# A change to a kernel

A Trainium2 kernel in raw Bass. Each change is traced through the code before it is run; then its result is given, and at the end why.

## The inputs

From the reference program:

~~~python
D_MODEL = 1024
BATCH = 1
SEQ = 512
DEPTH = 1
N_META = 16
BLOCK_Q = 128
RMS_EPS = 1e-6
MLA_HEADS = 16
MLA_Q_RANK = 256
MLA_KV_RANK = 128
MLA_NOPE_DIM = 64
MLA_ROPE_DIM = 32
MLA_V_DIM = 64
MLA_WIDTH = MLA_HEADS * MLA_V_DIM
MLA_SCALE = 1.0 / math.sqrt(MLA_NOPE_DIM + MLA_ROPE_DIM)
ROPE_THETA = 10000.0
FOX_HEADS = 16
FOX_HEAD_DIM = 64
FOX_WIDTH = FOX_HEADS * FOX_HEAD_DIM
FOX_SCALE = 1.0 / math.sqrt(FOX_HEAD_DIM)
IN_SPLITS = (MLA_Q_RANK, MLA_KV_RANK, MLA_ROPE_DIM, MLA_WIDTH,
             FOX_WIDTH, FOX_WIDTH, FOX_WIDTH, FOX_HEADS, FOX_WIDTH,
             D_MODEL, D_MODEL)
IN_WIDTH = sum(IN_SPLITS)
DEPTH_2 = 2
EPS = 1e-6
CONV_WIDTH = 3
A_HEADS = 8
A_HEAD_DIM = 64
A_WIDTH = A_HEADS * A_HEAD_DIM
POOL_WINDOWS = (2, 4, 8, 16)
B_GROUPS = len(POOL_WINDOWS)
B_GROUP_DIM = 128
B_WIDTH = B_GROUPS * B_GROUP_DIM
EVEN_IN = 3 * A_WIDTH + B_WIDTH
EVEN_MIX = A_WIDTH + B_WIDTH
CHUNK = 128
C_HEADS = 8
C_HEAD_DIM = 128
C_WIDTH = C_HEADS * C_HEAD_DIM
def setup_inputs(seed=0):
    out = dict(first_inputs(seed))
    for name, value in second_inputs(seed + 1).items():
        if name != "x":
            out[name + "_2"] = value
    return out
def setup_inputs(seed=0):
    import zlib
    import numpy as np
    out = dict(_drawn_inputs(seed))
    spreads = {}
    factors = {'sgu_norm_2': 4.754, 'b_spatial_2': 3.314, 'b_conv_ffn_2': 6.063}
    for name, (base, spread) in spreads.items():
        noise = np.random.default_rng([zlib.crc32(name.encode()), seed]).standard_normal(out[name].shape)
        drawn = base * np.exp(spread * noise) if base else spread * noise
        out[name] = __import__('jax').numpy.asarray(drawn.astype(out[name].dtype))
    for name, factor in factors.items():
        out[name] = (out[name] * factor).astype(out[name].dtype)
    return out
~~~

## The kernel

This version passes the check below. Parts that the changes do not touch are left out, as marked.

~~~python
from contextlib import ExitStack
import math
import numpy as np
import concourse.bass as bass
from concourse import mybir
F32 = mybir.dt.float32
F32R = mybir.dt.float32r
BF16 = mybir.dt.bfloat16
ACT = mybir.ActivationFunctionType
ALU = mybir.AluOpType
AX = mybir.AxisListType
P = 128
D = 1024
KT = D // P
SEQ = 512
META = 16
LEN = SEQ + META
HALF = LEN // 2
NQ = SEQ // P
EPS = 1e-6
# ... lines 21 to 26 left out
MLA_SCALE = 1.0 / math.sqrt(NOPE + ROPE)
# ... lines 28 to 30 left out
W_CQ = 0
W_CKV = W_CQ + Q_RANK
W_KPE = W_CKV + KV_RANK
W_ZM = W_KPE + ROPE
W_FQ = W_ZM + D
W_FK = W_FQ + D
W_FV = W_FK + D
W_F = W_FV + D
W_ZF = W_F + HEADS
W_GA = W_ZF + D
W_GB = W_GA + D
GROUPS = 4
DFF = 2816
FT = DFF // P
# ... lines 45 to 47 left out
VEC_ROWS = (("pre_g", 8), ("q_g", 2), ("kv_g", 1), ("post_g", 8), ("mix_g", 16), ("ffn_g", 16),
            ("pool_scale", 4), ("sgu_g", 8), ("conv_a", 12), ("final_g", 8))
FFN_ROWS = 4 * FT
# ... lines 51 to 54 left out
def vec_column(name, k=0):
    at = 0
    for n, rows in VEC_ROWS:
# ... lines 58 to 61 left out
N_VEC = sum(r for _, r in VEC_ROWS)
def plan_units():
    kinds, first = [], {}
    def phase(name, *ks):
        first[name] = len(kinds)
        kinds.extend(ks)
# ... lines 68 to 86 left out
KINDS, FIRST = plan_units()
def hybrid_blocks_kernel(nc, a, rope_t, consts, out):
    forget_dram = nc.dram_tensor("forget_rows", [HEADS, 2, LEN], F32, kind="Internal").ap()
    with ExitStack() as ctx:
# ... lines 91 to 93 left out
        def sem(name):
            if name not in sems:
                sems[name] = ctx.enter_context(nc.semaphore(name))
            return sems[name]
        ps = ctx.enter_context(nc.psum_tensor("ps", [P, 8 * 512], F32))
        def bank(b, lo=0, hi=512, rows=slice(0, P)):
            return ps[rows, b * 512 + lo:b * 512 + hi]
# ... lines 101 to 105 left out
        tmp = sb("tmp", [P, 5120])
# ... lines 107 to 110 left out
        vec = sb("vec", [P, N_VEC + 2 * FFN_ROWS])
        st = sb("stats", [P, 64])
        ident = cst[:, 0:128]
# ... lines 114 to 136 left out
        vs_r, at = view(ra, at, NQ, 2, D)
        ws_r = [view(ra, at + 2 * D * t, 2, D)[0] for t in range(NQ - 1)] + [view(ra, (KT - 2) * 2 * SEQ, 2, D)[0]]
        a_r, _ = view(ra, 0, FT, 2, SEQ)
        prob, at = view(tmp, 0, 2, LEN)
        v_f, _ = view(tmp, at, 1, LEN)
        rot, at = view(tmp, at, 1, SEQ)
        rt, at = view(tmp, at, 1, SEQ)
        prob_m, at = view(tmp, at, NQ, P)
        rope_s, at = view(tmp, at, 2, LEN)
        rbc, at = view(tmp, 0, 1, SEQ)
        acc, at = view(tmp, at, 1, SEQ)
        sq, at = view(tmp, at, 2, SEQ)
        rest = at
        sig, _ = view(tmp, rest, 4, SEQ)
        gpad, at = view(tmp, rest, 2, 516)
        cnv, at = view(tmp, at, 2, SEQ)
        hid, at = view(tmp, at, 1, SEQ)
        cpad, at = view(tmp, rest, 1, 516)
        ecv, at = view(tmp, at, 1, SEQ)
        zpad, at = view(tmp, at, 3, 8 + SEQ)
        wst, at = view(tmp, rest, 1, D)
        bbc, at = view(tmp, at, 1, D)
        odt, at = view(tmp, at, 2, SEQ)
        y_out = [tmp[:, lo:lo + D] for lo in (rest, rest + D, rest + 2 * D, 0)]
        x_again = [tmp[:, rest + D * b:rest + D * (b + 1)] for b in (2, 0, 1, 2)]
        y_bufs = [odt[:, 0, :], odt[:, 1, :], wst[:, 0, 0:SEQ], wst[:, 0, SEQ:D]]
        h = big[:, 0:KT, :]
        m2 = big[:, KT:16, :]
        ssx, rsx = st[:, 0:5], st[:, 5:10]
# ... lines 166 to 169 left out
        sd = st[:, 58:63]
        cqd, cqr = st[:, 10:14], st[:, 14:18]
        HI, LO = 0, 1
        PASSES = ((HI, HI), (HI, LO), (LO, HI))
        def vcol(name, k=0):
            c = vec_column(name) + k
            return vec[:, c:c + 1] if isinstance(k, int) else vec[:, bass.ds(c, 1)]
        def ffn_vec(layer, row, f):
            c = N_VEC + layer * FFN_ROWS + row * FT + f
            return vec[:, c:c + 1] if isinstance(f, int) else vec[:, bass.ds(c, 1)]
# ... lines 180 to 192 left out
        def w_load(sp, c, parts, i=0, k=0):
            if c >= 2 or k:
                sp.wait_ge(sem("w_lo"), num(c, i, k) - 1)
            for dst, src in parts:
                sp.dma_start(dst(raw[:, c % 2, :]), src).then_inc(sem(f"w_load{c % 2}"), 16)
# ... lines 198 to 218 left out
        def w_hi(act, c, i=0, k=0, kind=None):
# ... lines 220 to 223 left out
            act.wait_ge(sem(f"w_load{c % 2}"), 32 * (c // 2 + 1) + (i * (32 * half) if k else 0))
            if c >= 2:
                act.wait_ge(sem("w_used"), num(c, i, k) - 1)
            pieces = split_pairs(kind, raw[:, c % 2, :], wsp[:, c % 2, HI, :])
            for n, (src, dst) in enumerate(pieces):
                ins = act.copy(dst, src)
            ins.then_inc(sem("w_hi"), 1)
        def w_lo(dve, c, i=0, k=0, kind=None):
# ... lines 232 to 234 left out
            dve.wait_ge(sem("w_hi"), num(c, i, k) + 1)
# ... lines 236 to 240 left out
        def w_ready(pe, c, i=0, k=0):
            pe.wait_ge(sem("w_lo"), num(c, i, k) + 1)
        def w_tile(c, part, k, width=P):
            return wsp[:, c % 2, part, k * P:k * P + width]
        def panel(dram, col, rows=KT, row0=0):
            halves = [(rows // 2, rows), (0, rows // 2)]
            out_ = []
            for lo, hi in halves:
                src = dram[(row0 + lo) * P:(row0 + hi) * P, bass.ds(col, P)] if not isinstance(col, int) \
                    else dram[(row0 + lo) * P:(row0 + hi) * P, col:col + P]
                out_.append((lambda r, lo=lo, hi=hi: r[:, lo * P:hi * P].rearrange("p (k n) -> p k n", k=hi - lo),
                             src.rearrange("(k p) n -> p k n", p=P)))
            return out_
        def product(pe, out_ap, c, moving, ks=range(KT), start=True, stop=True, n0=0, ready=None):
            last = None
            total = [(k, ws, ms) for k in ks for ws, ms in PASSES]
            for n, (k, ws, ms) in enumerate(total):
                if ready and n % len(PASSES) == 0:
                    ready(k)
                last = pe.matmul(out_ap, w_tile(c, ws, k - n0), moving(k, ms),
                                 start=start and n == 0, stop=stop and n == len(total) - 1,
                                 skip_group_check=True)
            return last
        def u_real(k, part):
            return u[:, k, part, META:LEN]
        PRO = FIRST["pro"]
# ... lines 267 to 272 stand in the diff
        ksq = bigf[:, 0:3 * LEN].rearrange("p (t n) -> p t n", t=3)
        dg = bigf[:, 4 * LEN:5 * LEN]
        ckv_n = bigf[:, 3 * LEN:4 * LEN]
        kn = bigf[:, 5 * LEN:7 * LEN].rearrange("p (t n) -> p t n", t=2)
# ... lines 277 to 279 left out
        junk2 = bigf[:, 6 * D + 6 * P:7 * D + 6 * P]
# ... lines 281 to 285 left out
        def dma_x(sp):
            for t in range(NQ):
                sp.dma_start(nat[:, t, :], a["x"][0, t * P:(t + 1) * P, :]).then_inc(sem(f"x_in{t}"), 16)
                if t == 0:
# ... lines 290 to 297 stand in the diff
                       "final_g": a["final_norm_2"].rearrange("(a n) -> a n", a=1)}[name]
                sp.dma_start(stage[rows:rows + n, 0, :], src.rearrange("a (k p) -> (a k) p", p=P)) \
                    .then_inc(sem("vec_in"), 16)
                rows += n
            for layer in range(2):
                sp.dma_start(stage[0:3 * FT, 1 + layer, :],
                             a["conv_ffn_2"][layer].rearrange("a (k p) -> (a k) p", p=P)).then_inc(sem("vec_in"), 16)
                sp.dma_start(stage[3 * FT:4 * FT, 1 + layer, :],
                             a["b_conv_ffn_2"][layer:layer + 1].rearrange("a (k p) -> (a k) p", p=P)) \
                    .then_inc(sem("vec_in"), 16)
        def dma_rope(sp):
            sp.dma_start(fbias, a["fox_forget_b"].rearrange("a h -> h a"), allow_slow_non_contiguous=True) \
                .then_inc(sem("rope_in"), 16)
# ... lines 311 to 347 stand in the diff
                act.activation(u[:, k, HI, META:LEN], bank(k), ACT.Copy, scale=vcol("pre_g", k)) \
                    .then_inc(sem("u_hi"), 1)
                if k == 5:
                    w_hi(act, PRO + 1)
            act.copy(ident_b[:], ident).then_inc(sem("cst_r"), 1)
            act.copy(mask_b[:], cst[:, 128:256]).then_inc(sem("cst_r"), 1)
            w_hi(act, PRO + 2)
# ... lines 355 to 357 left out
            act.activation(fe, fe, ACT.Exp, scale=-1.0).then_inc(sem("f_act"), 1)
            act.wait_ge(sem("f_act"), 2)
            act.activation(fe, fe, ACT.Ln, bias=1.0).then_inc(sem("f_act"), 1)
            w_hi(act, PRO + 3)
            act.activation(ksq[:, 0, 0:SEQ], bank(2), ACT.Square).then_inc(sem("c_sq"), 1)
# ... lines 363 to 367 left out
            act.activation(cqr[:, 0:1], rsx[:, 0:1], ACT.Sqrt)
            act.wait_ge(sem("w_used"), PRO + 3)
            act.activation(ksq[:, 1, 0:SEQ], bank(3), ACT.Square).then_inc(sem("c_sq"), 1)
            w_hi(act, PRO + 4)
# ... lines 372 to 374 left out
            act.activation(cqd, bank(6, 0, NQ), ACT.Sqrt, scale=1.0 / (Q_RANK * MLA_SCALE ** 2),
                           bias=EPS / MLA_SCALE ** 2).then_inc(sem("c_sd"), 1)
# ... lines 377 to 381 left out
            act.wait_ge(sem("w_used"), PRO + 4)
            for half in range(2):
                ins = act.activation(ksq[:, 2, half * HALF:(half + 1) * HALF], bank(4 + half, 0, HALF), ACT.Square)
            ins.then_inc(sem("c_sq"), 1)
            w_hi(act, PRO + 5)
            act.wait_ge(sem("c_sum"), 2)
            act.activation(sd, bank(7, 0, 5), ACT.Sqrt, scale=1.0 / KV_RANK, bias=EPS).then_inc(sem("c_sd"), 1)
# ... lines 389 to 394 left out
        def pool_prologue(pool):
            pool.memset(ones[:], 1.0).then_inc(sem("ones"), 1)
            pool.memset(v_t.bitcast(F32), 0.0)
            pool.memset(v_m.bitcast(F32), 0.0).then_inc(sem("pads"), 1)
            pool.wait_ge(sem("pads"), 1)
            for n, rows in enumerate((q_t, k_t, q_t, k_t)):
                pool.memset(rows[64:96, 1 + 2 * (n // 2)].bitcast(F32), 0.0).then_inc(sem("rope_pads"), 1)
# ... lines 402 to 408 stand in the diff
                if c == PRO + 4:
                    pool_forget(pool)
# ... lines 411 to 420 stand in the diff
                dve.reciprocal(rsx[rows, t:t + 1], sd[rows, t:t + 1]).then_inc(sem("x_rs"), 1)
                dve.wait_ge(sem("x_rs"), n + 1)
# ... lines 423 to 440 stand in the diff
            dve.tensor_tensor(u[:, :, LO, 0:META], mt, u[:, :, HI, 0:META], ALU.subtract).then_inc(sem("u_lo"), 1)
            for k in range(KT):
                dve.wait_ge(sem("u_hi"), k + 2)
                dve.scalar_tensor_tensor(out=u[:, k, LO, META:LEN], in0=bank(k), scalar=vcol("pre_g", k),
                                         in1=u[:, k, HI, META:LEN], op0=ALU.mult, op1=ALU.subtract) \
                    .then_inc(sem("u_lo"), 1)
            halves = [(b, slice(half * HALF, (half + 1) * HALF)) for half, b in enumerate((0, 1))]
            dve.wait_ge(sem("w_used"), PRO + 1)
            dve.wait_ge(sem("rope_in"), 48)
            for b, cols in halves:
                ins = dve.tensor_scalar(fx[:, cols], bank(b, 0, HALF, rows=slice(0, HEADS)), fbias, None, ALU.add)
            ins.then_inc(sem("f_x"), 1)
            for s in range(2):
                for b, cols in halves:
                    ins = dve.tensor_tensor(kro[64:96, s, cols], bank(b, 0, HALF, rows=slice(32 + 32 * s, 64 + 32 * s)),
                                            rope_s[64:96, s, cols], ALU.mult)
            ins.then_inc(sem("kpe_t"), 1)
            dve.wait_ge(sem("kpe_t"), 1)
# ... lines 459 to 464 stand in the diff
            dve.wait_ge(sem("f_dve"), 1)
            dve.wait_ge(sem("ones"), 1)
            dve.tensor_tensor_scan(fx, ones[0:HEADS, 0:1].to_broadcast([HEADS, LEN]), fm, 0.0, ALU.mult, ALU.add) \
                .then_inc(sem("f_dve"), 1)
# ... lines 469 to 476 left out
            dve.tensor_tensor(dg[:, 0:SEQ].rearrange("p (t n) -> p t n", t=NQ),
                              ident.rearrange("p (a n) -> p a n", a=1).to_broadcast([P, NQ, P]),
                              cqr.rearrange("p (t a) -> p t a", a=1).to_broadcast([P, NQ, P]), ALU.mult) \
                .then_inc(sem("c_dg"), 1)
# ... lines 481 to 486 stand in the diff
            for t in range(2):
                dve.wait_ge(sem("c_hi"), 1 + t)
                dve.tensor_tensor(cq_r[:, t, LO, :], kn[:, t, 0:SEQ], cq_r[:, t, HI, :], ALU.subtract) \
                    .then_inc(sem("c_lo"), 1)
            dve.wait_ge(sem("c_sd"), 2)
            dve.reciprocal(rsx, sd).then_inc(sem("c_rs"), 1)
            dve.wait_ge(sem("c_rs"), 2)
            dve.tensor_tensor(dg[:, 0:SEQ].rearrange("p (t n) -> p t n", t=NQ),
                              ident.rearrange("p (a n) -> p a n", a=1).to_broadcast([P, NQ, P]),
                              rsx[:, 0:NQ].rearrange("p (t a) -> p t a", a=1).to_broadcast([P, NQ, P]), ALU.mult)
            dve.tensor_scalar(dg[:, SEQ:LEN], ident[:, P - META:P], rsx[:, 4:5], None, ALU.mult) \
                .then_inc(sem("c_dg"), 1)
            dve.wait_ge(sem("c_rb"), 2)
            for half in range(2):
                cols = slice(half * HALF, (half + 1) * HALF)
                ins = dve.scalar_tensor_tensor(out=ckv_n[:, cols], in0=bank(4 + half, 0, HALF), scalar=vcol("kv_g"),
                                               in1=ksq[:, 2, cols], op0=ALU.mult, op1=ALU.mult)
            ins.then_inc(sem("c_n"), 1)
# ... lines 505 to 547 stand in the diff
            pe.wait_ge(sem("c_sq"), 2)
            for t in range(NQ):
                for k in range(2):
                    ins = pe.matmul(bank(6, t, t + 1), ksq[:, k, t * P:(t + 1) * P], ones[:, 0:1],
                                    start=k == 0, stop=k == 1)
# ... lines 553 to 558 stand in the diff
            pe.wait_ge(sem("c_rb"), 1)
            for t in range(5):
                lo = t * P if t < NQ else LEN - P
                ins = pe.matmul(bank(7, t, t + 1), ksq[:, 2, lo:lo + P], ones[:, 0:1], start=True, stop=True)
# ... lines 563 to 575 left out
        def scored(b):
            i = b % NQ
            if i < NQ - 1:
                return bank(B_S + i % 2, 0, META + n_real(b))
            return ps[:, B_S * 512:(B_S + 2) * 512].rearrange("p (a n) -> p a n", a=2)[:, :, 0:HALF]
        def probs(b):
            i = b % NQ
            if i < NQ - 1:
                return prob[:, b % 2, 0:META + n_real(b)]
# ... lines 585 to 587 left out
        def pe_scores(pe, pr, b, fox, par, turn):
# ... lines 589 to 612 left out
            if i < NQ - 1:
                n = META + n_real(b)
                for m, (qs, ks) in enumerate(PASSES):
                    pe.matmul(bank(B_S + i % 2, 0, n), q_i[qs], k_t[rows, slot, ks, 0:n], start=m == 0, stop=False,
# ... lines 617 to 619 left out
            else:
                for half in range(2):
                    for m, (qs, ks) in enumerate(PASSES):
                        pe.matmul(bank(B_S + half, 0, HALF), q_i[qs], k_t[rows, slot, ks, half * HALF:(half + 1) * HALF],
# ... lines 624 to 627 left out
        def pe_transposes(pe, pr, b):
# ... lines 629 to 631 left out
            for j in range(b % NQ + 1):
                ins = pe.transpose(bank(B_T, j * P, (j + 1) * P),
                                   prob[:, b % 2, META + j * P:META + (j + 1) * P], ident)
            ins.then_inc(sem("transposed"), 1)
        def pe_transposes_meta(pe, pr):
            pe.wait_ge(sem("pm_copied"), 8 * pr + 8)
            for i in range(NQ):
                ins = pe.transpose(bank(B_S + 1, i * P, (i + 1) * P), prob_m[:, i, :], ident)
# ... lines 640 to 642 left out
        def pe_values(pe, pr, par, hh, blocks=range(NQ)):
# ... lines 644 to 648 left out
            for j in blocks:
                for n, (vs, pp) in enumerate(PASSES):
# ... lines 651 to 653 left out
            if hh == 1:
                pe.wait_ge(sem("pm_split"), pr + 1)
                for n, (vs, pp) in enumerate(PASSES):
# ... lines 657 to 659 left out
        def mla_q(pe, b, c, tile):
            for n, (k, ws, ms) in enumerate([(k, ws, ms) for k in range(2) for ws, ms in PASSES]):
                g = 2 * k + tile
                ins = pe.matmul(bank(b), wsp[:, c % 2, ws, g * P:(g + 1) * P], cq_r[:, k, ms, :],
# ... lines 664 to 667 left out
        def products_mla(pe, s, c, kk=0, i=0):
            later = not (isinstance(s, int) and s == 0)
            qkv, zm, zf = mla_units(s, c)
            def k_and_meta():
                if later:
                    w_ready(pe, qkv, i, kk)
# ... lines 674 to 679 left out
                for n, (ws, ms) in enumerate(PASSES):
                    for half in range(2):
                        pe.matmul(bank(2 + half, 0, HALF), wk[ws], ckv_r[:, ms, half * HALF:(half + 1) * HALF],
                                  start=n == 0, stop=n == 2)
                for n, (ws, ms) in enumerate(PASSES):
                    ins = pe.matmul(bank(B_META, V_META, V_META + P), ckv_r[:, ms, 0:P], wv[ws],
                                    start=n == 0, stop=n == 2)
                ins.then_inc(sem("k_done"), 1)
            def q_rope():
                if not later:
                    w_ready(pe, qkv)
# ... lines 691 to 695 left out
            def v():
                pe.wait_ge(sem("rotating"), s + 1)
                wv = [wsp[:, qkv % 2, part, 640:768] for part in range(2)]
                for t in range(NQ):
                    for n, (ws, ms) in enumerate(PASSES):
                        ins = pe.matmul(bank(1, t * P, (t + 1) * P), ckv_r[:, ms, META + t * P:META + (t + 1) * P],
                                        wv[ws], start=n == 0, stop=n == 2)
                ins.then_inc(sem("w_used"), 1)
            def z(b, c, ks):
                if ks[0] == 0:
                    w_ready(pe, c, i, kk)
# ... lines 707 to 710 left out
                ins = product(pe, bank(b), c, u_real, ks, start=ks[0] == 0, stop=ks[-1] == KT - 1)
                if ks[-1] == KT - 1:
                    ins.then_inc(sem("w_used"), 1)
            def z_mla(*ks):
                z(2, zm, ks)
            def z_fox(*ks):
                z(0, zf, ks)
# ... lines 718 to 729 left out
        def products_fox(pe, s, c, kk=0, i=0):
            def feature(j, k):
                if k == 0:
                    w_ready(pe, c + j, i, kk)
# ... lines 734 to 743 left out
                if j == 0:
                    ins = product(pe, bank(1), c, u_real, (k,), start=k == 0, stop=k == KT - 1)
                else:
                    banks = ((0, 3), (2, 1))[j - 1]
                    for n, (ws, ms) in enumerate(PASSES):
                        for half, b in enumerate(banks):
                            ins = pe.matmul(bank(b, 0, HALF), w_tile(c + j, ws, k),
                                            u[:, k, ms, half * HALF:(half + 1) * HALF],
# ... lines 752 to 754 left out
                    ins.then_inc(sem("w_used"), 1)
# ... lines 756 to 759 left out
        def products_gates(pe):
            def part(b):
                j, q = divmod(b, 4)
                if q == 0:
                    w_ready(pe, MIX + j)
                if b == 0:
                    pe.wait_ge(sem("k_split"), STEPS)
                ins = product(pe, bank(j), MIX + j, u_real, (2 * q, 2 * q + 1), start=q == 0, stop=q == 3)
                if q == 3:
                    ins.then_inc(sem("w_used"), 1)
            return [lambda b=b: part(b) for b in range(8)]
        def fox_v_transposes(pe, s):
            pe.wait_ge(sem("v_copied"), s - PAIRS + 1)
            for t in range(NQ):
                pe.transpose(bank(2, t * P, (t + 1) * P), v_f[:, 0, META + t * P:META + (t + 1) * P], ident)
            pe.transpose(bank(B_META, V_META, V_META + P, rows=slice(0, META)), v_f[:, 0, 0:META], ident) \
# ... lines 776 to 799 left out
        def act_exp(act, pr, b):
# ... lines 801 to 804 left out
            act.activation(probs(b), scored(b), ACT.Exp, bias=neg[:, b:b + 1], accum_out=rs[:, b:b + 1]) \
# ... lines 806 to 820 left out
            act.wait_ge(sem("w_used"), num(c, i, kk) + 1)
# ... lines 822 to 829 left out
        def k_pieces(gemm, par):
            slot = 2 * par
            banks = (2, 3) if gemm == "mla" else (0, 3)
            return [(bank(b, 0, HALF, rows=slice(64 * hh, 64 * hh + 64)), k_t[0:HD, slot + hh],
                     slice(half * HALF, (half + 1) * HALF)) for half, b in enumerate(banks) for hh in range(2)]
        def v_pieces(part, gemm, par):
# ... lines 836 to 838 left out
            for hh in range(2):
                out_.append((bank(B_META, V_META + 64 * hh, V_META + 64 * hh + 64, rows=slice(0, META)),
                             v_m[32 * hh:32 * hh + META, par, part, 64 * hh:64 * hh + 64]))
# ... lines 842 to 845 left out
        def act_q(act, s, c, gemm, par, kk=0, i=0):
# ... lines 847 to 849 left out
                act.wait_ge(sem("w_used"), num(c, i, kk) + 1)
            old_scores_done(act, s)
            for src, dst in q_pieces(gemm, par):
                ins = act.copy(dst[:, HI, :], src) if gemm == "mla" else \
                    act.activation(dst[:, HI, :], src, ACT.Copy, scale=FOX_SCALE)
# ... lines 855 to 866 left out
                act.wait_ge(sem("w_used"), num(c + 1, i, kk) + 1)
# ... lines 868 to 872 left out
            act.wait_ge(sem("w_used"), num(c + 2, i, kk) + 1)
# ... lines 874 to 885 left out
                act.wait_ge(sem("w_used"), num(mla_units(s, c)[0], i, kk) + 1)
# ... lines 887 to 893 left out
        O_ORDER = EARLY_O + tuple(t for t in range(16) if t not in EARLY_O)
# ... lines 895 to 904 left out
        def act_first(act, c, nxt):
            act_z(act, 0, 6, c)
            w_hi(act, c + 2)
# ... lines 908 to 911 left out
            w_hi(act, nxt)
            act_z(act, PAIRS, 7, c + 2)
        def act_step(act, s, attn, gemm, par, c, kk=0, i=0, nxt=None):
# ... lines 915 to 918 left out
            for b in range(8):
                act_exp(act, pr, b)
                if gemm == "gates":
                    if b in (0, 5):
                        w_hi(act, MIX + (1 if b == 0 else 2))
# ... lines 924 to 1211 left out
        def pe_mix(pe):
            def body(n, first, last):
                for j in range(2 if first else 0, 4):
# ... lines 1215 to 1223 left out
                    ks = [t for t in O_ORDER if t < KT] if first and j == 2 else range(KT)
                    product(pe, bank(j), c, moving, ks, ready=ready).then_inc(sem("w_used"), 1)
            loop(pe, KT, body)
        def act_mix(act):
            act.wait_ge(sem("gated"), STEPS)
            o_split_hi(act, O_ORDER[len(EARLY_O):])
            def body(n, first, last):
                for j in range(2):
                    act.wait_ge(sem("w_used"), MIX + j + 1 + 4 * n)
# ... lines 1233 to 1237 left out
                if last:
                    for k in range(KT - 1):
                        act.wait_ge(sem("mixed"), k + 1)
                        act.copy(u[:, k, HI, META:LEN], h[:, k, :]).then_inc(sem("mr_hi"), 1)
                act.wait_ge(sem("w_used"), MIX + 3 + 4 * n)
                w_hi(act, MIX + 4, n, 4, "full")
                act.wait_ge(sem("w_used"), MIX + 4 + 4 * n)
                w_hi(act, MIX + 5, n, 4, "full")
                if last:
                    act.wait_ge(sem("mixed"), KT)
                    act.copy(u[:, KT - 1, HI, META:LEN], h[:, KT - 1, :]).then_inc(sem("mr_hi"), 1)
# ... lines 1249 to 1254 left out
        def dve_mix(dve):
            dve.wait_ge(sem("w_lo"), MIX + 4)
            o_split_lo(dve, O_ORDER[len(EARLY_O):])
            def body(n, first, last):
# ... lines 1259 to 1265 left out
                    dve.wait_ge(sem("w_used"), MIX + j + 3 + 4 * n)
# ... lines 1267 to 1273 left out
                dve.tensor_tensor(dst, s2, s3, ALU.add).then_inc(sem("mixed"), 1)
# ... lines 1275 to 1297 left out
                            .then_inc(sem("w_used"), 1)
# ... lines 1299 to 1305 left out
                                .then_inc(sem("w_used"), 1)
# ... lines 1307 to 1310 left out
        def load_residual(sp, name, dram, after_first=None):
# ... lines 1312 to 1324 left out
        def act_residual(act, name, gain, tag):
            c0, per = FIRST[name], res_units(name)
            def body(i, first, last):
                for j in range(2):
                    for m in range(per):
                        c = c0 + per * j + m
                        act.wait_ge(sem("w_used"), num(c, i, 2 * per) + 1)
# ... lines 1332 to 1341 left out
                    if gain:
                        hn = h[:, idx(n), :]
                        dst = u[:, n, HI, META:LEN] if isinstance(n, int) else u[:, bass.ds(n, 1), HI, META:LEN]
                        act.activation(dst, hn, ACT.Copy, scale=vcol(*gain_at(gain, n))).then_inc(sem("hs_hi"), 1)
                    sqj = sq[:, j, :] if isinstance(n, int) else sq[:, j:j + 1, :]
                    act.activation(sqj, h[:, idx(n), :], ACT.Square).then_inc(sem("squared"), 1)
# ... lines 1348 to 1350 left out
        def dve_residual(dve, name, gain, tag):
            c0, per = FIRST[name], res_units(name)
            def body(i, first, last):
                for j in range(2):
# ... lines 1355 to 1361 left out
                    dve.wait_ge(sem("w_used"), num(c0 + per * j + per - 1, i, 2 * per) + 1)
                    hn = h[:, idx(n), :]
                    b = bank(j) if isinstance(n, int) else bank(j).rearrange("p (a n) -> p a n", a=1)
                    dve.tensor_tensor(hn, b, hn, ALU.add).then_inc(sem("h_tile"), 1)
# ... lines 1366 to 1411 left out
        def act_stats(act, tag, bc=True, tok=False):
            act.wait_ge(sem("summed"), norms_done(tag))
            if tok:
                act.activation(sstok, bank(6, 0, NQ), ACT.Sqrt, scale=1.0 / D, bias=EPS).then_inc(sem("rms_tok"), 1)
            if bc:
                act.activation(rbc[:, 0, :], bank(7), ACT.Sqrt, scale=1.0 / D, bias=EPS).then_inc(sem("rms"), 1)
# ... lines 1418 to 1435 left out
        def pe_out(pe):
            for n in range(KT):
# ... lines 1438 to 1443 left out
                        .then_inc(sem("w_used"), 1)
                else:
                    product(pe, bank(n % 4), OUT + n, u_real, range(KT - 1), stop=False)
                    pe_token_sums(pe, "out", 6, False)
                    product(pe, bank(n % 4), OUT + n, u_real, (KT - 1,), start=False).then_inc(sem("w_used"), 1)
# ... lines 1449 to 1462 left out
        def act_out(act):
            act.activation(rtok[:, 0:1], ones[:, 0:1], ACT.Sqrt)
            for n in range(KT):
                act.wait_ge(sem("w_used"), OUT + n + 1)
                if n >= 2:
                    act.wait_ge(sem("acc_done"), n - 1)
                act.activation(sq[:, n % 2, :], bank(n % 4), ACT.Square).then_inc(sem("squared"), 1)
# ... lines 1470 to 1476 left out
            act.activation(sstok, bank(6, 0, NQ), ACT.Sqrt, scale=1.0 / D, bias=EPS).then_inc(sem("rms"), 1)
# ... lines 1478 to 1480 left out
            for n in range(KT):
# ... lines 1482 to 1486 left out
                act.activation(sq[:, n % 2, :], h[:, n, :], ACT.Square).then_inc(sem("squared"), 1)
        POOL_SCALED = (1, 3, 5)
        def dve_out(dve):
# ... lines 1490 to 1501 left out
            def scale(n):
                scaled[n] = len(scaled) + 1
                dve.tensor_tensor(m2[:, n, :], m2[:, n, :], bank(7), ALU.mult).then_inc(sem("res"), 1)
            def add(n):
# ... lines 1506 to 1509 left out
                dve.scalar_tensor_tensor(out=h[:, n, :], in0=m2[:, n, :], scalar=vcol("post_g", n),
                                         in1=h[:, n, :], op0=ALU.mult, op1=ALU.add).then_inc(sem("h_tile"), 1)
# ... lines 1512 to 1558 left out
        def pe_even(pe):
# ... lines 1560 to 1567 left out
                        ins.then_inc(sem("w_used"), 1)
# ... lines 1569 to 1576 left out
            product(pe, bank(2), EZ + 2, u_real, range(4, KT), start=False).then_inc(sem("w_used"), 1)
            w_ready(pe, EZ + 3)
            product(pe, bank(3), EZ + 3, u_real).then_inc(sem("w_used"), 1)
            for g in range(GROUPS):
                for j in range(3):
# ... lines 1582 to 1587 left out
                    product(pe, bank(4 + j), conv_unit(g) + j, u_real).then_inc(sem("w_used"), 1)
# ... lines 1589 to 1596 left out
        def act_even(act):
# ... lines 1598 to 1612 left out
            act.activation(sstok, bank(6, 0, NQ), ACT.Sqrt, scale=1.0 / D, bias=EPS).then_inc(sem("rms"), 1)
# ... lines 1614 to 1636 left out
                    act.wait_ge(sem("w_used"), POOL + 1)
# ... lines 1638 to 1663 left out
                dve.wait_ge(sem("w_used"), EZ + g + 1)
# ... lines 1665 to 1686 left out
                dve.wait_ge(sem("w_used"), conv_unit(g) + 1)
# ... lines 1688 to 1692 left out
                dve.wait_ge(sem("w_used"), conv_unit(g) + 2)
# ... lines 1694 to 1701 left out
                dve.wait_ge(sem("w_used"), conv_unit(g) + 3)
# ... lines 1703 to 1765 left out
        def pe_ffn(pe, layer, tag):
            c0 = FIRST[("ffn", layer)]
            def body(i, first, last):
                for j in range(4):
# ... lines 1770 to 1772 left out
                    if not first:
                        f = 2 * i + j // 2
                        pe.wait_ge(sem("ffn_g_read" if j % 2 == 0 else "ffn_a_done"), FT * layer + f - 1)
                    product(pe, bank(j), c0 + j, u_real, ready=h_ready(pe, tag) if first and j == 0 else None) \
                        .then_inc(sem("w_used"), 1)
# ... lines 1778 to 1780 left out
        def act_ffn(act, layer, tag):
            c0 = FIRST[("ffn", layer)]
            act_stats(act, tag)
            act.wait_ge(sem("ffn_gz"), layer + 1)
            def body(i, first, last):
                for j in range(2):
                    f = 2 * i + j
                    c = c0 + 2 * j
                    act.wait_ge(sem("w_used"), num(c, i, 4) + 1)
                    w_hi(act, c + 2 + i * 4) if last and j else w_hi(act, c + 2, i, 4, "full")
                    act.wait_ge(sem("ffn_g_read"), FT * layer + f + 1)
                    if not first:
                        act.wait_ge(sem("ffn_a_done"), FT * layer + f - 1)
                    act.activation(cnv[:, j, :], gpad[:, j, 0:SEQ], ACT.Copy, scale=ffn_vec(layer, 0, f)) \
                        .then_inc(sem("ffn_tap"), 1)
                    act.wait_ge(sem("ffn_conv"), 2 * FT * layer + 2 * f + 2)
                    act.activation(cnv[:, j, :], cnv[:, j, :], ACT.Silu, bias=ffn_vec(layer, 3, f)) \
                        .then_inc(sem("ffn_silu"), 1)
                    act.wait_ge(sem("w_used"), num(c + 1, i, 4) + 1)
                    w_hi(act, c + 3 + i * 4) if last and j else w_hi(act, c + 3, i, 4, "full")
                    act.wait_ge(sem("ffn_a_done"), FT * layer + f + 1)
# ... lines 1802 to 1804 left out
        def pool_ffn(pool, layer, tag):
            pool.wait_ge(sem("rbc"), norms_done(tag))
            def body(i, first, last):
                for j in range(2):
                    pool.wait_ge(sem("ffn_silu"), FT * layer + 2 * i + j + 1)
# ... lines 1810 to 1812 left out
        def dve_ffn(dve, layer, tag):
# ... lines 1814 to 1816 left out
            def body(i, first, last):
                for j in range(2):
                    f = 2 * i + j
                    c = c0 + 2 * j
                    dve.wait_ge(sem("w_used"), num(c, i, 4) + 1)
                    if not first:
                        dve.wait_ge(sem("ffn_conv"), 2 * FT * layer + 2 * f - 2)
# ... lines 1824 to 1826 left out
                    dve.wait_ge(sem("ffn_tap"), FT * layer + f + 1)
                    for tap in (1, 2):
                        dve.scalar_tensor_tensor(out=cnv[:, j, :], in0=gpad[:, j, tap:tap + SEQ],
                                                 scalar=ffn_vec(layer, tap, f), in1=cnv[:, j, :],
                                                 op0=ALU.mult, op1=ALU.add).then_inc(sem("ffn_conv"), 1)
                        if tap == 1:
                            dve.wait_ge(sem("ffn_conv"), 2 * FT * layer + 2 * f + 1)
                    w_lo(dve, c + 3 + i * 4) if last and j else w_lo(dve, c + 3, i, 4, "full")
                    dve.wait_ge(sem("ffn_scaled"), FT * layer + f + 1)
                    dve.wait_ge(sem("w_used"), num(c + 1, i, 4) + 1)
                    if not (first and j == 0):
                        dve.wait_ge(sem("ffn_a_lo"), FT * layer + f)
                    dve.tensor_tensor(hid[:, 0, :], bank(2 * j + 1), cnv[:, j, :], ALU.mult) \
                        .then_inc(sem("ffn_a_done"), 1)
                    dve.wait_ge(sem("ffn_a_hi"), FT * layer + f + 1)
# ... lines 1842 to 1863 left out
        def pe_odd(pe):
# ... lines 1865 to 1883 left out
                ins.then_inc(sem("w_used"), 1)
# ... lines 1885 to 1891 left out
            def u_product(n):
                w_ready(pe, OU + n)
                pe.wait_ge(sem("ov_read"), n + 1) if n < 4 else pe.wait_ge(sem("ou_read"), n - 3)
                product(pe, bank(n % 4), OU + n, u_real).then_inc(sem("w_used"), 1)
# ... lines 1896 to 1912 left out
        def act_odd(act):
            act_stats(act, "down0", bc=True, tok=True)
            for m in range(2 * KT):
                act.wait_ge(sem("w_used"), OV + m + 1)
                w_hi(act, OV + m + 2)
                for n in V_CHUNKS.get(m, ()):
# ... lines 1919 to 1924 left out
                    act.activation(v, bank(4 * half + t), ACT.Gelu, scale=rtok[:, t:t + 1]).then_inc(sem("ov_read"), 1)
# ... lines 1926 to 1929 left out
                    act.activation(sq[:, 0, :], v, ACT.Square, accum_out=ssv_part[:, n:n + 1]).then_inc(sem("sqv"), 1)
                if m == 10:
                    act.wait_ge(sem("ssv"), 1)
                    act.activation(ssv, ssv, ACT.Sqrt, scale=1.0 / D, bias=EPS).then_inc(sem("sdv"), 1)
# ... lines 1934 to 1949 left out
        def dve_odd(dve):
# ... lines 1951 to 1959 left out
            for m in range(1, 2 * KT):
# ... lines 1961 to 1966 left out
                if m == 10:
                    dve.wait_ge(sem("sqv"), 2 * NQ)
                    dve.tensor_tensor(ssv, ssv_part[:, 0:4], ssv_part[:, 4:8], ALU.add).then_inc(sem("ssv"), 1)
# ... lines 1970 to 1980 left out
                    dve.wait_ge(sem("w_used"), OU + n + 1)
                    dve.tensor_tensor(m2[:, n, :], bank(n % 4), rbc[:, 0, :], ALU.mult).then_inc(sem("ou_read"), 1)
            for hd in range(C_HEADS):
# ... lines 1984 to 1990 left out
                dve.scalar_tensor_tensor(out=y.rearrange("p (t n) -> p t n", t=NQ),
# ... lines 1992 to 1994 left out
                                         op0=ALU.mult, op1=ALU.add).then_inc(sem("gate"), 1)
# ... lines 1996 to 2050 left out
        def act_final(act):
            act.wait_ge(sem("summed"), norms_done("down1"))
            act.activation(sstok, bank(0, 0, NQ), ACT.Sqrt, scale=1.0 / D, bias=EPS).then_inc(sem("rms_tok"), 1)
# ... lines 2054 to 2156 left out
def constant_tables():
    i = np.arange(P)
    ident = np.eye(P, dtype=np.float32)
# ... lines 2160 to 2185 left out
~~~

## The check

Each version is built for the chip and then run in the instruction-level simulator with its race detector on. The run must end, and the outputs must be finite and agree with the reference within bounds. A version can fail by a data race, a semaphore race, a deadlock, NaN or inf, wrong values, a read of memory that it has not written, or a refusal by the build. The simulator fills memory that was never written with NaN and refuses most reads of bytes that still belong to an earlier tile.

## Change 1, to the kernel above

~~~diff
--- before.py
+++ after.py
@@ -267,6 +267,7 @@
         nat = big.rearrange("p a b -> p (a b)")[:, 0:5 * D].rearrange("p (t d) -> p t d", t=5)
         junk = big.rearrange("p a b -> p (a b)")[:, 5 * D:6 * D]
         stage = tmp[:, 0:3 * P].rearrange("p (s n) -> p s n", s=3)
+        stage_g = tmp[0:KT, 3 * P:4 * P]
         w_in = a["w_in"][0]
         bigf = big.rearrange("p a b -> p (a b)")
         mt = bigf[:, 6 * D + 5 * P:6 * D + 6 * P].rearrange("p (k n) -> p k n", k=KT)
@@ -290,8 +291,8 @@
                     sp.dma_start(cst[:], consts).then_inc(sem("cst_in"), 16)
         def dma_vectors(sp):
             rows = 0
-            for name, n in VEC_ROWS:
-                src = {"pre_g": a["pre_norm_g"], "q_g": a["mla_q_norm_g"], "kv_g": a["mla_kv_norm_g"],
+            for name, n in VEC_ROWS[1:]:
+                src = {"q_g": a["mla_q_norm_g"], "kv_g": a["mla_kv_norm_g"],
                        "post_g": a["post_norm_g"], "mix_g": a["norm_mix_2"], "ffn_g": a["norm_ffn_2"],
                        "pool_scale": a["pool_scale_2"], "sgu_g": a["sgu_norm_2"],
                        "conv_a": a["conv_a_2"][0],
@@ -311,37 +312,41 @@
             for rows in (64, 96):
                 sp.dma_start(rope_s[rows:rows + 32, :, :], rope_t.rearrange("(s p) n -> p s n", s=2)) \
                     .then_inc(sem("rope_in"), 16)
-        N_VEC_DMA = 16 * (len(VEC_ROWS) + 4)
+        N_VEC_DMA = 16 * (len(VEC_ROWS) + 3)
         def load_prologue(sp):
             dma_x(sp)
             w_load(sp, PRO, [
                 (lambda r, at_=at_, n=n: r[:, 0:UNIT].rearrange("p (k n) -> p k n", k=KT)[:, :, at_:at_ + n],
                  w_in[:, col:col + n].rearrange("(k p) n -> p k n", p=P))
                 for at_, n, col in ((0, HEADS, W_F), (32, ROPE, W_KPE))])
+            w_load(sp, PRO + 1, panel(w_in, W_CQ))
             dma_vectors(sp)
-            w_load(sp, PRO + 1, panel(w_in, W_CQ))
-            sp.wait_ge(sem("vec_tr"), 1)
             dma_rope(sp)
             w_load(sp, PRO + 2, panel(w_in, W_CQ + P))
             w_load(sp, PRO + 3, panel(w_in, W_CKV))
         def act_prologue(act):
             act.dma_start(nat[0:META, 4, :], a["meta_tokens"]).then_inc(sem("meta_in"), 16)
+            act.dma_start(stage_g, a["pre_norm_g"].rearrange("a (k p) -> (a k) p", p=P)).then_inc(sem("cst_in"), 16)
             act.wait_ge(sem("x_ms"), 1)
             act.activation(cqd[:, 0:1], cqr[:, 0:1], ACT.Sqrt)
-            for t in range(NQ):
+            act.wait_ge(sem("meta_in"), 16)
+            act.activation(junk[0:META, :], nat[0:META, 4, :], ACT.Square, accum_out=ssx[0:META, 4:5]) \
+                .then_inc(sem("x_ss"), 1)
+            act.wait_ge(sem("x_ss"), 1)
+            act.activation(sd[0:META, 4:5], ssx[0:META, 4:5], ACT.Sqrt, scale=1.0 / D, bias=EPS) \
+                .then_inc(sem("x_sd"), 1)
+            for n, t in enumerate((0, 1, 3)):
                 act.wait_ge(sem(f"x_in{t}"), 16)
-                if t:
-                    act.wait_ge(sem("x_ss"), t)
                 act.activation(junk, nat[:, t, :], ACT.Square, accum_out=ssx[:, t:t + 1]).then_inc(sem("x_ss"), 1)
-                if t == 0:
+                if t == 3:
                     act.wait_ge(sem("x_ms"), 2)
-                    act.activation(sd[0:META, 4:5], ssx[0:META, 4:5], ACT.Sqrt, scale=1.0 / D, bias=EPS) \
+                    act.activation(sd[:, 2:3], ssx[:, 2:3], ACT.Sqrt, scale=1.0 / D, bias=EPS) \
                         .then_inc(sem("x_sd"), 1)
-                act.wait_ge(sem("x_ss"), t + 1)
+                act.wait_ge(sem("x_ss"), n + 2)
                 act.activation(sd[:, t:t + 1], ssx[:, t:t + 1], ACT.Sqrt, scale=1.0 / D, bias=EPS) \
                     .then_inc(sem("x_sd"), 1)
             w_hi(act, PRO)
-            act.wait_ge(sem("meta_t"), 2)
+            act.wait_ge(sem("meta_t"), 3)
             act.copy(u[:, :, HI, 0:META], mt).then_inc(sem("u_hi"), 1)
             for k in range(KT):
                 act.wait_ge(sem("x_tr"), k + 1)
@@ -402,7 +407,6 @@
                 pool.wait_ge(sem("rope_pads"), n + 1)
             pool.wait_ge(sem("x_sc"), 5)
             w_lo(pool, PRO)
-            pool.wait_ge(sem("vec"), 1)
             pool.memset(prob_m, 0.0).then_inc(sem("pads"), 1)
             for c in range(PRO + 1, PRO + 6):
                 w_lo(pool, c)
@@ -411,10 +415,6 @@
         def dve_prologue(dve):
             dve.memset(st[:, 0:18], 1.0).then_inc(sem("x_ms"), 1)
             dve.wait_ge(sem("x_ms"), 1)
-            dve.wait_ge(sem("meta_in"), 16)
-            dve.tensor_tensor_reduce(out=junk2[0:META, :], in0=nat[0:META, 4, :], in1=nat[0:META, 4, :], scale=1.0,
-                                     scalar=0.0, op0=ALU.mult, op1=ALU.add, accum_out=ssx[0:META, 4:5]) \
-                .then_inc(sem("x_ms"), 1)
             def normalise(n, t):
                 rows = slice(0, P if t < NQ else META)
                 dve.wait_ge(sem("x_sd"), n + 1)
@@ -423,18 +423,18 @@
                 dve.tensor_scalar(nat[rows, t, :], nat[rows, t, :], rsx[rows, t:t + 1], None, ALU.mult) \
                     .then_inc(sem("x_sc"), 1)
             normalise(0, NQ)
+            dve.wait_ge(sem("meta_t"), 1)
+            dve.tensor_copy(vec[:, 0:KT], bank(7, 384, 384 + KT)).then_inc(sem("vec"), 1)
             normalise(1, 0)
-            dve.wait_ge(sem("vec_tr"), 1)
-            dve.tensor_copy(vec[:, 0:N_VEC], bank(7, 0, N_VEC))
-            for layer in range(2):
-                ins = dve.tensor_copy(vec[:, N_VEC + layer * FFN_ROWS:N_VEC + (layer + 1) * FFN_ROWS],
-                                      bank(7, 128 * (layer + 1), 128 * (layer + 1) + FFN_ROWS))
-            ins.then_inc(sem("vec"), 1)
             dve.wait_ge(sem("vec"), 1)
-            dve.wait_ge(sem("meta_t"), 1)
+            dve.wait_ge(sem("meta_t"), 2)
             gains = vec[:, 0:KT].rearrange("p (k a) -> p k a", a=1).to_broadcast([P, KT, META])
-            dve.tensor_tensor(mt, bank(6, 0, KT * META).rearrange("p (k n) -> p k n", k=KT), gains, ALU.mult) \
+            dve.tensor_tensor(mt, bank(6, 384, 512).rearrange("p (k n) -> p k n", k=KT), gains, ALU.mult) \
                 .then_inc(sem("meta_t"), 1)
+            dve.wait_ge(sem("x_in2"), 16)
+            dve.tensor_tensor_reduce(out=junk2, in0=nat[:, 2, :], in1=nat[:, 2, :], scale=1.0,
+                                     scalar=0.0, op0=ALU.mult, op1=ALU.add, accum_out=ssx[:, 2:3]) \
+                .then_inc(sem("x_ms"), 1)
             for t in range(1, NQ):
                 normalise(t + 1, t)
             dve.wait_ge(sem("u_hi"), 1)
@@ -459,6 +459,12 @@
             for hh in range(2):
                 ins = dve.tensor_tensor(kro[pe_rows(hh), 2, :], kro[64:96, 0, :], kro[64:96, 1, :], ALU.add)
             ins.then_inc(sem("kpe_rot"), 1)
+            dve.wait_ge(sem("vec_tr"), 1)
+            dve.tensor_copy(vec[:, KT:N_VEC], bank(7, 0, N_VEC - KT))
+            for layer in range(2):
+                ins = dve.tensor_copy(vec[:, N_VEC + layer * FFN_ROWS:N_VEC + (layer + 1) * FFN_ROWS],
+                                      bank(7, 128 * (layer + 1), 128 * (layer + 1) + FFN_ROWS))
+            ins.then_inc(sem("vec"), 1)
             dve.wait_ge(sem("f_act"), 3)
             dve.scalar_tensor_tensor(out=fm, in0=fx, scalar=0.0, in1=fe, op0=ALU.min, op1=ALU.subtract) \
                 .then_inc(sem("f_dve"), 1)
@@ -481,6 +487,7 @@
             dve.wait_ge(sem("forget_hi"), 1)
             dve.tensor_tensor(forget_r[:, LO, :], fx, forget_r[:, HI, :], ALU.subtract).then_inc(sem("forget_lo"), 1)
             dve.wait_ge(sem("c_rb"), 1)
+            dve.wait_ge(sem("vec"), 2)
             for t in range(2):
                 dve.scalar_tensor_tensor(out=kn[:, t, 0:SEQ], in0=bank(2 + t), scalar=vcol("q_g", t),
                                          in1=ksq[:, 0, 0:SEQ], op0=ALU.mult, op1=ALU.mult).then_inc(sem("c_n"), 1)
@@ -505,43 +512,53 @@
             dve.wait_ge(sem("c_hi"), 3)
             dve.tensor_tensor(ckv_r[:, LO, :], ckv_n, ckv_r[:, HI, :], ALU.subtract).then_inc(sem("c_lo"), 1)
         def pe_prologue(pe):
-            pe.wait_ge(sem("cst_in"), 16)
-            pe.wait_ge(sem("vec_in"), N_VEC_DMA)
-            pe.transpose(bank(7, 0, N_VEC), stage[0:N_VEC, 0, :], ident[0:N_VEC, 0:N_VEC])
-            for layer in range(2):
-                ins = pe.transpose(bank(7, 128 * (layer + 1), 128 * (layer + 1) + FFN_ROWS),
-                                   stage[0:FFN_ROWS, 1 + layer, :], ident[0:FFN_ROWS, 0:FFN_ROWS])
-            ins.then_inc(sem("vec_tr"), 1)
+            pe.wait_ge(sem("cst_in"), 32)
+            pe.transpose(bank(7, 384, 384 + KT), stage_g, ident[0:KT, 0:KT]).then_inc(sem("meta_t"), 1)
             pe.wait_ge(sem("x_sc"), 1)
             for k in range(KT):
-                ins = pe.transpose(bank(6, k * META, (k + 1) * META), nat[0:META, 4, k * P:(k + 1) * P],
+                ins = pe.transpose(bank(6, 384 + k * META, 384 + (k + 1) * META), nat[0:META, 4, k * P:(k + 1) * P],
                                    ident[0:META, 0:META])
             ins.then_inc(sem("meta_t"), 1)
             for t in range(NQ):
                 pe.wait_ge(sem("x_sc"), t + 2)
                 for k in range(KT):
                     if t == 0 and k == 6:
-                        pe.wait_ge(sem("meta_t"), 2)
+                        pe.wait_ge(sem("meta_t"), 3)
                     ins = pe.transpose(bank(k, t * P, (t + 1) * P), nat[:, t, k * P:(k + 1) * P], ident)
                     if t == NQ - 1:
                         ins.then_inc(sem("x_tr"), 1)
-            def halves(c, banks, ks, width=P):
+            def vectors():
+                pe.wait_ge(sem("vec_in"), N_VEC_DMA)
+                n = N_VEC - KT
+                pe.transpose(bank(7, 0, n), stage[0:n, 0, :], ident[0:n, 0:n])
+                for layer in range(2):
+                    ins = pe.transpose(bank(7, 128 * (layer + 1), 128 * (layer + 1) + FFN_ROWS),
+                                       stage[0:FFN_ROWS, 1 + layer, :], ident[0:FFN_ROWS, 0:FFN_ROWS])
+                ins.then_inc(sem("vec_tr"), 1)
+            def halves(c, banks, ks, width=P, passes=(0, 1, 2)):
                 for k in ks:
-                    for n, (ws, ms) in enumerate(PASSES):
+                    for n in passes:
+                        ws, ms = PASSES[n]
                         for half, b in enumerate(banks):
                             ins = pe.matmul(bank(b, 0, HALF, rows=slice(0, width)), w_tile(c, ws, k, width),
                                             u[:, k, ms, half * HALF:(half + 1) * HALF],
                                             start=k == 0 and n == 0, stop=k == KT - 1 and n == 2,
                                             skip_group_check=True)
                 return ins
-            w_ready(pe, PRO)
+            pe.wait_ge(sem("w_hi"), PRO + 1)
             for k in range(KT):
                 pe.wait_ge(sem("u_lo"), max(k, 1) + 2)
-                ins = halves(PRO, (0, 1), (k,), 96)
-            ins.then_inc(sem("w_used"), 1)
-            for t in range(2):
-                w_ready(pe, PRO + 1 + t)
-                product(pe, bank(2 + t), PRO + 1 + t, u_real).then_inc(sem("w_used"), 1)
+                halves(PRO, (0, 1), (k,), 96, (0, 1))
+                if k == 4:
+                    w_ready(pe, PRO)
+                if k >= 4:
+                    halves(PRO, (0, 1), (2 * k - 8, 2 * k - 7), 96, (2,)) if k < KT - 1 else None
+            halves(PRO, (0, 1), (6, 7), 96, (2,)).then_inc(sem("w_used"), 1)
+            w_ready(pe, PRO + 1)
+            product(pe, bank(2), PRO + 1, u_real).then_inc(sem("w_used"), 1)
+            vectors()
+            w_ready(pe, PRO + 2)
+            product(pe, bank(3), PRO + 2, u_real).then_inc(sem("w_used"), 1)
             w_ready(pe, PRO + 3)
             halves(PRO + 3, (4, 5), range(3))
             pe.wait_ge(sem("ones"), 1)
@@ -553,6 +570,7 @@
             ins.then_inc(sem("c_sum"), 1)
             halves(PRO + 3, (4, 5), range(3, KT)).then_inc(sem("w_used"), 1)
             pe.wait_ge(sem("c_dg"), 1)
+            pe.wait_ge(sem("vec"), 2)
             pe.matmul(bank(7), ones[:], dg[:, 0:SEQ], start=True, stop=True).then_inc(sem("c_bc"), 1)
         def pe_ckv_sums(pe):
             pe.wait_ge(sem("c_sq"), 3)
~~~

### Trace

1. Hunks in order.
 - `stage_g = tmp[0:KT, 3*P:4*P]` is new.
 - `dma_vectors` drops `pre_g`, and `N_VEC_DMA` becomes 16*(10+3).
 - `load_prologue` moves unit PRO+1 ahead of the vectors and drops the `vec_tr` wait.
 - ACT issues the `stage_g` DMA on `cst_in`, takes the meta squares, and handles tiles 0, 1, 3. Its mt wait becomes `meta_t` 3.
 - Pool drops the `vec` wait before `prob_m`.
 - DVE copies `vec[:, 0:8]` from bank 7 columns 384..391, reads meta from bank 6 columns 384..511, and takes tile 2's squares into `junk2`.
 - DVE copies the other vectors after `kpe_rot`, and waits `vec` 2 before `q_g`.
 - PE splits the vector transposes into `vectors()`, reorders the PRO passes, and waits `vec` 2 before the bank 7 broadcast.

2. Vector rows. `VEC_ROWS[1:]` has 9 entries, plus 2 per layer for two layers: 13 DMAs, and 16*(10+3)=208 matches. N_VEC = 8+2+1+8+16+16+4+8+12+8 = 83. Stage rows now begin at `q_g`, so 75 rows transpose to bank 7 columns 0..74 and go to `vec[:, 8:83]`. `vec_column("q_g")` is 8, so they match. The FFN blocks take columns 128..215 and 256..343. `stage_g` is [8,128], giving [128,8] at 384..391, which becomes vec columns 0..7. Values are right.

3. `cst_in` receives 16 from SP and 16 from ACT. Is a partial count able to pass? `pe.wait_ge(sem("cst_in"), 32)` needs the full sum of both DMAs, so the Trainium skill's warning on DMA engines sharing a semaphore does not bite. No printed wait still uses 16.

4. `meta_t`. PE adds 1 (gain transpose) and 2 (meta transposes), and DVE adds 3 (mt). DVE waits 1, then 2; ACT and PE wait 3. The TensorE page states that matmuls complete in program order, so 1 can only be the gain transpose. DVE's increment follows its wait for 2. No ambiguity.

5. Bank conflicts early on. PE writes bank 7, then bank 6, while DVE reads bank 7: different banks. DVE reads bank 6 only after `meta_t` 2. PE reaches banks 6 and 7 for t=0 at k=6 behind `meta_t` 3. That increment follows `dve.wait_ge(sem("vec"), 1)`, so both DVE reads are finished.

6. ACT statistics.
 - `x_ms` is 1 from the memset and 2 from tile 2's reduction.
 - `x_ss`: meta 1, t0 2, t1 3, t3 4. The waits are 1, then n+2 = 2, 3, 4. Each also separates successive writes of `junk`.
 - `x_sd`: meta 1, t0 2, t1 3, then at t=3 tile 2 gives 4 and tile 3 gives 5.
 - `normalise(n, t)` waits n+1: meta 1, t0 2, t1 3, t2 4, t3 5. The mapping is exact.

7. Could ACT and DVE wait on each other at t=3? ACT waits `x_ms` 2. DVE reaches the reduction after `normalise(1, 0)`, which needs `x_sd` 2, already given, and after `meta_t` 2, which PE gives after `x_sc` 1. No cycle. DVE waits `x_in2` itself, and its later in-place write of tile 2 comes behind `x_sd` 4, which depends on `x_ms` 2.

8. Memory for the reduction: `junk2` spans 6912..7935 and `mt` ends at 6912. `big` is indexed up to 16 tiles, and its declaration is left out, but the same columns were already written on 16 rows. All 128 rows are written now. Prologue views in left-out lines might share them, but any DVE, ACT or PE use after the x chain is ordered behind `x_ms` 2. The meta squares by ACT precede DVE's in-place scaling through `x_sd` 1.

9. `pre_g` use: ACT's `vcol("pre_g", k)` comes after `meta_t` 3, which implies `vec` 1. DVE waits `vec` 1 itself. Closed.

10. Pool's `prob_m` no longer waits. From the views, `prob` ends at 1056, `rot` at 1568, `rt` at 2080, so `prob_m` is 2080..2591. `stage` is 0..383 and `stage_g` 384..511. Disjoint. `rope_s` is 2592..3647, so its earlier DMA does not touch `stage` either.

11. Did the dropped `vec_tr` wait order `fbias` with anything? `vec_tr` used to depend only on `cst_in`, `vec_in` and the transposes, so it protected only `stage`. The declaration of `fbias` is left out, as are those of `fx`, `fe`, `fm` and `kro`. The stage now stays live until `vectors()`, while DVE may already write `fx` and `kro` after `w_used` PRO+1. Whether any of these lie in tmp columns 0..383 cannot be settled by the printed lines; no printed line puts them there.

12. PRO product. PE waits `w_hi` PRO+1; only ACT raises it there, in unit order. Passes 0 and 1 use the HI weight only. k=0 waits `u_lo` 3, so both banks 0 and 1 have been read by DVE, and ACT's reads are behind `u_hi`. Middle: k=4 waits `u_lo` 6, then `w_ready(PRO)`, then pass 2 for k 0,1. k=5 covers 2,3; k=6 covers 4,5; k=7 none; the final call covers 6,7. Each (k, pass) appears once per bank. `start` holds only for k=0, n=0, `stop` only for k=7, n=2, which is the last matmul of each bank. `halves` returns that last matmul, so `w_used` covers everything.

13. Is the unit's 96-column tile complete in HI at `w_hi`? Columns 16..31 and 64..95 are not loaded by the DMA; what handles them is in left-out lines. The printed Pool prologue has no write of them before `w_lo`, so no printed writer loses its ordering.

14. Can PE stall at `w_ready(PRO)`? Pool waits `x_sc` 5 and `w_hi` 1. DVE reaches five scalings without PRO products, and ACT issues `w_hi(PRO)` before waiting on `meta_t`. No cycle. For PRO+1, ACT's `w_hi` is at k=5 of its own loop.

15. `vectors()` writes bank 7 after `u_lo` 9, so ACT's and DVE's reads of `bank(7)` are over. DVE reads banks 0 and 1 meanwhile, and ACT bank 2: other banks. PE then writes bank 3. DVE's vector copies wait `vec_tr`. PE's next bank 7 write is the broadcast, behind `pe.wait_ge(sem("vec"), 2)`. ScalarE/VectorE queues are strict FIFO by the Trainium skill's PSUM page, and the increment sits on the last of three copies.

16. Does DVE waiting `vec_tr` hold up PE? PE reaches `vectors()` after unit PRO+1, which needs nothing that DVE does after its `vec_tr` wait. `c_dg` comes later on DVE, and PE waits for it after `vectors()`. `vec_in` needs only SP DMAs issued before any SP wait. No cycle.

17. Later readers of vec: `q_g` is behind `vec` 2 on DVE, which also covers the same-engine read-after-write warned of on the VectorE page. `kv_g` follows it. Other engines reach later gains through `c_n` and the PE broadcast, both after `vec` 2.

18. Weighing: counts, banks and orders close. The riskiest new access is the late read of `stage` together with the late bank 7 writes. The bank is closed by `pe.wait_ge(sem("vec"), 2)` and `u_lo` 9; the stage region rests on left-out view lines. The forecast is a pass, with a data race on `stage` as the remaining risk.

Verdict before the run: it passes the check (chance of passing: 80 in 100).

### Result

The version passed the check. It also gave the right result on a Trainium2 chip.

## Why change 1 passed

A near version failed with a data race:

~~~text
PsumBankConflict: PSUM bank conflict (core 0): PE WRITE(ps) and the earlier DVE READ(ps) both use PSUM bank 6, partitions 0-31, and nothing orders them: the earlier instruction is DVE instruction #7 and engine PE is only synchronized with DVE instructions through #6.
Prior Instruction I-4396 : DVE TensorTensor wait:S[meta_t]>=2 out=[dt.float32@big_set+6784:[[8192, 128], [1, 128]]] in=[dt.float32@ps_set+3456:[[4096, 128], [1, 128]], dt.float32@vec_set:[[259, 128], [1, 8], [0, 16]]] op=AluOpType.mult  update:S[meta_t]++1
[cut]
~~~

From that version to this one:

~~~diff
--- before.py
+++ after.py
@@ -523,5 +523,5 @@
                 pe.wait_ge(sem("x_sc"), t + 2)
                 for k in range(KT):
-                    if t == NQ - 1 and k == 6:
+                    if t == 0 and k == 6:
                         pe.wait_ge(sem("meta_t"), 3)
                     ins = pe.transpose(bank(k, t * P, (t + 1) * P), nat[:, t, k * P:(k + 1) * P], ident)
~~~

The tightest place is PE's first x transposes against DVE's meta read. DVE's `dve.tensor_tensor(mt, bank(6, 384, 512)...)` reads bank 6 while PE goes on to `bank(k, t * P, (t + 1) * P)`. At t=0, k=6 that writes bank 6, columns 0..127. The columns are disjoint, but the Trainium skill's PSUM page makes bank × quadrant the unit of collision.

In this version `if t == 0 and k == 6: pe.wait_ge(sem("meta_t"), 3)` stands before that write, and `meta_t` 3 is the increment on the DVE read itself. The bank 7 gain copy is earlier on DVE, and DVE waits `vec` 1 before the read, so k=7 is covered too. No cycle arises: DVE needs only `meta_t` 2 and ACT's `x_sd` 2.

The near version had `t == NQ - 1`, so tiles 0 to 2 wrote banks 6 and 7 with only the `x_sc` waits. Its message fits: the read at `ps_set+3456` (6·512+384) is DVE #7, after memset, reciprocal, scale, gain copy, reciprocal, scale. PE was synchronized only through #6, the scale that raises `x_sc` to 2. The message names the pair. The near version's behaviour on a chip is not run; the skill page says such an overlap raises an error.

The trace in hindsight. The forecast was right. Step 5 decided it: it puts PE's t=0 entry into banks 6 and 7 behind `meta_t` 3, and step 4 shows that only DVE's read can raise that value. Steps 8, 11, 13 and 17 leaned on left-out lines. For step 8, the near message prints a row of 8192 for `big_set`, so `junk2`, ending at 7935, fits. The pass settles in the simulator whether `stage` is overwritten before `vectors()`, whether the unloaded HI columns are readable at `w_hi`, and whether later gain readers are ordered; the correct run on a chip agrees. The closing step names `stage` and the late bank 7 writes as riskiest, whereas the near run broke at bank 6.

To carry over. When operands move to spare columns of a PSUM bank that another engine's loop will soon write, check that the wait sits before the first trip that enters the bank, not the last, and that it covers the read; disjoint columns do not separate two engines.
